# A change to a kernel

A Trainium2 kernel in Tile. Each change is traced through the code before it is run; then its result is given, and at the end why.

## The inputs

From the reference program:

~~~python
D_MODEL = 1024
BATCH = 1
SEQ = 512
DEPTH = 2
DEC_BATCH = 1
DEC_SEQ = 256
PAST_LEN = 128
GRID_W = 64
BLOCK = 128
HEAD_DIM = 64
MIX_WIDTH = D_MODEL
EPS = 1e-6
ROPE_THETA = 10000.0
A_HEADS = 4
A_KV = 2
WINDOW = 128
B_HEADS = 4
B_Q_RANK = 256
B_KV_RANK = 128
B_NOPE = 64
B_ROPE = 32
B_V = 64
C_HEADS = 4
C_KV = 2
D_HEADS = 4
D_QK = 32
D_V = 64
N_ALIBI = A_HEADS + D_HEADS
D_FF = 2816
CONV_W = 3
IN_SIZES = (
    A_HEADS * HEAD_DIM, A_KV * HEAD_DIM, A_KV * HEAD_DIM,
    B_Q_RANK, B_KV_RANK, B_ROPE,
    C_HEADS * HEAD_DIM, C_KV * HEAD_DIM, C_KV * HEAD_DIM,
    D_HEADS * 2 * D_QK, D_HEADS * 2 * D_QK, D_HEADS * D_V,
)
IN_WIDTH = sum(IN_SIZES)
kernel_name = "hybrid_parallel_heads_encoder"
_drawn_inputs = setup_inputs
def setup_inputs(seed: int = 0) -> dict:
    key = jax.random.key(seed)
    ks = jax.random.split(key, 24)
    f32 = jnp.float32
    L = DEPTH
    def nrm(k, shape, scale):
        return jax.random.normal(k, shape, f32) * scale
    def gain(k, shape):
        return 1.0 + 0.05 * jax.random.normal(k, shape, f32)
    return {
        "x_prompt": nrm(ks[0], (BATCH, SEQ, D_MODEL), 1.0),
        "x_sample": nrm(ks[1], (DEC_BATCH, DEC_SEQ, D_MODEL), 1.0),
        "g_attn": gain(ks[2], (L, D_MODEL)),
        "w_in": nrm(ks[3], (L, D_MODEL, IN_WIDTH), D_MODEL ** -0.5),
        "a_sink": nrm(ks[4], (L, A_HEADS), 0.5),
        "b_q_norm": gain(ks[5], (L, B_Q_RANK)),
        "b_w_q_up": nrm(ks[6], (L, B_Q_RANK, B_HEADS * (B_NOPE + B_ROPE)), B_Q_RANK ** -0.5),
        "b_kv_norm": gain(ks[7], (L, B_KV_RANK)),
        "b_w_kv_up": nrm(ks[8], (L, B_KV_RANK, B_HEADS * (B_NOPE + B_V)), B_KV_RANK ** -0.5),
        "c_q_norm": gain(ks[9], (L, HEAD_DIM)),
        "c_k_norm": gain(ks[10], (L, HEAD_DIM)),
        "d_lambda_q1": nrm(ks[11], (L, D_QK), 0.1),
        "d_lambda_k1": nrm(ks[12], (L, D_QK), 0.1),
        "d_lambda_q2": nrm(ks[13], (L, D_QK), 0.1),
        "d_lambda_k2": nrm(ks[14], (L, D_QK), 0.1),
        "d_sub_norm": gain(ks[15], (L, D_V)),
        "w_out": nrm(ks[16], (L, MIX_WIDTH, D_MODEL), MIX_WIDTH ** -0.5),
        "g_ffn": gain(ks[17], (L, D_MODEL)),
        "w_up": nrm(ks[18], (L, D_MODEL, 2 * D_FF), D_MODEL ** -0.5),
        "b_up": nrm(ks[19], (L, 2 * D_FF), 0.02),
        "conv_w": nrm(ks[20], (L, CONV_W, 2 * D_FF), CONV_W ** -0.5),
        "conv_b": nrm(ks[21], (L, 2 * D_FF), 0.02),
        "w_down": nrm(ks[22], (L, D_FF, D_MODEL), D_FF ** -0.5),
        "g_final": gain(ks[23], (D_MODEL,)),
    }
def setup_inputs(seed=0):
    import zlib
    import numpy as np
    out = dict(_drawn_inputs(seed))
    spreads = {}
    factors = {'a_sink': 6.299,
     'b_q_norm': 8.0,
     'b_kv_norm': 7.535,
     'c_q_norm': 8.0,
     'c_k_norm': 8.0,
     'd_lambda_k2': 3.559,
     'b_up': 2.81,
     'conv_b': 2.74}
    for name, (base, spread) in spreads.items():
        noise = np.random.default_rng([zlib.crc32(name.encode()), seed]).standard_normal(out[name].shape)
        drawn = base * np.exp(spread * noise) if base else spread * noise
        out[name] = jnp.asarray(drawn.astype(out[name].dtype))
    for name, factor in factors.items():
        out[name] = (out[name] * factor).astype(out[name].dtype)
    return out
~~~

## The kernel

This version passes the check below. Parts that the changes do not touch are left out, as marked.

~~~python
import math
from contextlib import ExitStack
import numpy as np
import concourse.bass as bass
from concourse import mybir
from concourse._compat import with_exitstack
F32 = mybir.dt.float32
F32R = mybir.dt.float32r
AF = mybir.ActivationFunctionType
ALU = mybir.AluOpType
AX = mybir.AxisListType
PSUM = bass.MemoryType.PSUM
DRAM = bass.MemoryType.DRAM
P = 128
L = 2
KT = 8
TP, TS = 512, 256
T = TP + TS
NT = T // P
SEQ = ((0, TP), (TP, TS))
FT = 22
EPS = 1e-6
NEG = -1.0e30
CHUNKS = ((0, 8), (8, 15), (15, 22))
TILES = {
    "bckv": 768, "bcq0": 512, "bcq1": 640, "ak": 256, "aq0": 0, "aq1": 128,
    "ck": 1184, "cq0": 928, "cq1": 1056, "dk0": 1696, "dq0": 1440, "dk1": 1824, "dq1": 1568,
}
TNAMES = list(TILES)
G_ATTN, G_FFN, BQN, BKVN, CQN, CKN, DSUB, SINK, LAM, BUP, CONVW, CONVB = (
    0, 8, 16, 18, 19, 20, 21, 22, 26, 154, 198, 330)
NPAR = 374
C_ID, C_BLK, C_ONE, C_DQS, C_AT, C_DT, C_KC, C_KS = 0, 128, 130, 131, 133, 517, 1413, 1541
NCON = 1669
WO_PARTS = ((6, 7), (0, 1, 4, 5, 2, 3))
WO_AT = [sum(len(q) for q in WO_PARTS[:i]) for i in range(len(WO_PARTS))]
RING, TMP_BUFS, P_BUFS, PT_BUFS, GH_BUFS = 32, 3, 9, 2, 9
MQ, W_BUFS = 0, 4
LAST_M = 4
WARM = 18
WSPLIT = 512
HOLD, HOLD_Y = 6, 3
ENG = {"xl": "pdd", "wl": "p", "ul": "ppd", "ssA": "p", "ssB": "ppd", "ssC": "ppd", "ssD": "p", "rot": "p",
       "rot2": "d", "cq": "d", "bl": "dpp", "ql": "p", "olD": "p", "ol": "pdd", "olz": "pd", "acc": "ddp",
       "rbc": "d", "pl": "d", "cmb": "d"}
WHOLD, DHOLD = (1, 3), (6, 7)
PLAN = """
dk0.s dq0.s dk1.s dk0.p dq0.p dq1.p dq1.s vd.0 1D0p vd.s ropec 1D0s 1D1p vd.1 1D1s 2D0p 2D0s
dk1.p 1D2p 2D1p 1D2s vac.s vac.0 ak.s 2D1s 1D3p ak.p aq0.p cv6.s 2D2p 2D2s 1A0p vac.1 aq0.s 1D3s
2D3p 1A0s 1A1p 1A1s aq1.p ck.s aq1.s cq0.s 1A2p 2A0p 1A2s 2A0s cq0.p 2A1p 2D3s 1A3s 1A3p ck.p
2A2p 2A3s cq1.p 1C0p 2A2s latkv.p 2C0p 1C0s cv0.p 2A1s cq1.s 1C1p latkv.s latq.s 2C0s 2A3p
latq.p vb.0 ropeb cv7.p 1C1s 2C1p vb.1 ropek ropeq.s vb.s ropeq.p 1C3s 2C1s 1C2p pq0.s cv1.s
pq0.p cv0.s 1C3p 2C3p pk0.p pq1.s cv1.p pk0.s 1C2s cv6.p 1B0p reload 1B0s pk1.s 2C2p 2C2s 1B1p
2B0p pq1.p cv4.s pk1.p cv7.s 1B1s w03.p w01.s w03.s w02.s 2C3s w05.s w07.s 1B2s w06.p 1B2p cv5.s
w07.p 1B3s w00.p 2B1p 2B0s 2B1s w00.s 2B2s 2B3s 1B3p cv2.s cv3.s w06.s 2B2p 2B3p w04.p w04.s
w02.p cv5.p cv3.p w05.p cv2.p w01.p cv4.p
"""
@with_exitstack
def encoder(ctx: ExitStack, tc, a, y):
    nc = tc.nc
    mq = nc.scalar if MQ else nc.sync
    act, dve, pool, pe = nc.scalar, nc.vector, nc.gpsimd, nc.tensor
    cp = ctx.enter_context(tc.tile_pool(name="cp", bufs=1))
    rp = ctx.enter_context(tc.tile_pool(name="rp", bufs=RING))
    wp = ctx.enter_context(tc.tile_pool(name="wp", bufs=W_BUFS))
    pp = ctx.enter_context(tc.tile_pool(name="pp", bufs=2))
    ps = ctx.enter_context(tc.tile_pool(name="ps", bufs=1, space=PSUM))
    dp = ctx.enter_context(tc.tile_pool(name="dp", bufs=1, space=DRAM))
    con = cp.tile([P, NCON], F32, name="con")
    ident = con[:, C_ID:C_ID + P]
    mhalf = cp.tile([P, 12], F32, name="mhalf")
    pool.memset(mhalf, -0.5)
    def bank(tag, bufs):
        return ps.tile([P, 512], F32, tag=tag, bufs=bufs, name=tag)
    def b_mm():
        return bank("mm", 2)
    def b_sc():
        return bank("sc", 2)
    def b_pt():
        return bank("pt", 2)
    def b_o():
        return bank("o", 1)
    def b_r():
        return bank("r", 1)
    def slot(nm, dtype=F32R):
        return rp.tile([P, T], dtype, tag="t", name=nm)
    def tmp(nm="tmp"):
        return pp.tile([P, T], F32, tag="tmp", bufs=TMP_BUFS, name=nm)
    def behind(later, earlier):
        tc.add_manual_dep(later.ins, earlier.ins.name,
                          mybir.DependencyInfo(mybir.DependencyClass.NoSync, mybir.DependencyReason.DATA),
                          reason="issue order")
    lane = {}
    def queue(*ins):
        for i in ins:
            e = i.ins.engine
            if e in lane:
                behind(i, lane[e])
            lane[e] = i
    turn = {}
    def eng(nm):
        i = turn[nm] = turn.get(nm, -1) + 1
        return {"d": dve, "p": pool, "a": act}[ENG[nm][i % len(ENG[nm])]]
    def lo(eng, out, src, hi):
        return eng.tensor_tensor(out, src, hi.bitcast(F32), op=ALU.subtract)
    def load_weights(src, n):
        raw = wp.tile([P, 1024], F32, tag="wraw", bufs=2, name="wraw")
        nc.sync.dma_start(out=raw[:, :n], in_=src)
        return raw
    def weights(src, n):
        raw = load_weights(src, n)
        h = wp.tile([P, 1024], F32R, tag="wh", name="wh")
        l = wp.tile([P, 1024], F32R, tag="wl", name="wl")
        act.activation(h[:, :n], raw[:, :n], AF.Copy)
        for c in range(0, n, WSPLIT):
            sl = slice(c, min(c + WSPLIT, n))
            lo(eng("wl"), l[:, sl], raw[:, sl], h[:, sl])
        return h, l
    def small_weights(src, n):
        raw = wp.tile([P, 1024], F32, tag="wraw", bufs=2, name="uraw")
        nc.sync.dma_start(out=raw[:, :n], in_=src)
        h = wp.tile([P, 256], F32R, tag="uh", bufs=2, name="uh")
        l = wp.tile([P, 256], F32R, tag="ul", bufs=2, name="ul")
        act.activation(h[:, :n], raw[:, :n], AF.Copy)
        lo(eng("ul"), l[:, :n], raw[:, :n], h[:, :n])
        return h, l
    def move(out, in_):
        mq.dma_start(out=out.bitcast(F32), in_=in_.bitcast(F32))
    def acc3(out, terms):
        first = None
        for i, ((ah, al), (bh, bl)) in enumerate(terms):
            m = pe.matmul(out, ah, bh, start=i == 0, stop=False)
            first = first or m
            pe.matmul(out, ah, bl, start=False, stop=False)
            pe.matmul(out, al, bh, start=False, stop=i == len(terms) - 1)
        return first
    def rstd(sqs, n, ncol, dim, banks=None):
        nt = n // P
        b1, b2 = banks or (b_r, b_r)
        s = b1()
        rhs = con[:, C_ONE:C_ONE + 1] if ncol == 1 else con[:, C_BLK:C_BLK + 2]
        for t in range(nt):
            for i, sq in enumerate(sqs):
                m1 = pe.matmul(s[:, t * ncol:(t + 1) * ncol], sq[:, t * P:(t + 1) * P], rhs,
                               start=i == 0, stop=i == len(sqs) - 1)
        out = spread(s, n, ncol, dim, b2)
        marks.insert(0, m1)
        return out
    def spread(s, n, ncol, dim, b2):
        nt = n // P
        r = pp.tile([P, 8], F32, tag="rst", bufs=4, name="rst")
        m = nt * ncol
        m3 = dve.tensor_scalar(r[:, :m], s[:, :m], 1.0 / dim, EPS, op0=ALU.mult, op1=ALU.add)
        pool.tensor_tensor(r[:, :m], r[:, :m], mhalf[:, :m], op=ALU.pow)
        out = b2()
        if ncol > 1:
            w = tmp("rbc")
            wide = w[:, :n].rearrange("p (c d) -> p c d", c=m)
            src = r[:, :m].unsqueeze(2).to_broadcast([P, m, P // ncol])
            e = eng("rbc")
            if e is act:
                act.activation(wide, src, AF.Copy)
            else:
                e.tensor_copy(wide, src)
        for t in range(nt):
            src = w[:, t * P:(t + 1) * P] if ncol > 1 else r[:, t:t + 1].to_broadcast([P, P])
            m2 = pe.transpose(out[:, t * P:(t + 1) * P], src, ident)
        marks[:] = [m2, m3]
        return out
    marks = []
    sums = {}
    normed = []
    def xsquare(x, k, si):
        off, n = SEQ[si]
        sl = slice(off, off + n)
        if "acc" not in sums:
            sums["acc"] = pp.tile([P, T], F32, tag="acc", bufs=1, name="acc")
        acc = sums["acc"]
        if si not in sums:
            sums[si] = [acc[:, sl]]
            act.activation(acc[:, sl], x[k][:, sl], AF.Square)
        else:
            sq = pp.tile([P, TP], F32, tag="ot", bufs=3, name="sq")
            act.activation(sq[:, :n], x[k][:, sl], AF.Square)
            i = eng("acc").tensor_tensor(acc[:, sl], acc[:, sl], sq[:, :n], op=ALU.add)
            if si == 0 and normed and k >= normed[0]:
                behind(i, normed[1])
    def xstat(si):
        r = rstd(sums.pop(si), SEQ[si][1], 1, KT * P, (b_r, b_sc))
        if not (0 in sums or 1 in sums):
            sums.clear()
            normed.clear()
        return r
    def xnorm(x, si, g, xh, xl, r=None, hold=None):
        off, n = SEQ[si]
        sl = slice(off, off + n)
        r = r or xstat(si)
        for k in range(KT):
            t = tmp("xt") if xh else slot("y", F32)
            i = dve.scalar_tensor_tensor(t[:, :n], x[k][:, sl], g[:, k:k + 1], r[:, :n], op0=ALU.mult, op1=ALU.mult)
            if hold and k >= hold[0]:
                behind(i, hold[1])
            if xh is None:
                nc.sync.dma_start(out=y[:, k * T + off:k * T + off + n], in_=t[:, :n])
            else:
                act.activation(xh[k][:, sl], t[:, :n], AF.Copy)
                lo(eng("xl"), xl[k][:, sl], t[:, :n], xh[k][:, sl])
        if si == 1:
            normed[:] = [HOLD, i]
    def pair_tiles(nm):
        h = [slot(f"{nm}h{k}") for k in range(KT)]
        l = [slot(f"{nm}l{k}") for k in range(KT)]
        return h, l
    def attention(l, x, par, sm, xin, loads, ready):
        lam_init = 0.8 - 0.6 * math.exp(-0.3 * l)
        def small(nm, n):
            return pp.tile([P, n], F32, tag=nm, bufs=1, name=nm)
        xh, xl = xin if xin else pair_tiles("x")
        g = par[:, G_ATTN:G_ATTN + KT]
        wcache = {}
        def wt(nm):
            if nm not in wcache:
                wcache[nm] = weights(a["w_in"][l, TNAMES.index(nm)], 1024)
            return wcache[nm]
        def proj(nm, si):
            h, lw = wt(nm)
            off, n = SEQ[si]
            out = b_mm()
            acc3(out[:, :n], [((h[:, k * P:(k + 1) * P], lw[:, k * P:(k + 1) * P]),
                               (xh[k][:, off:off + n], xl[k][:, off:off + n])) for k in range(KT)])
            return out
        def nat_weights(src, w):
            parts = []
            for k0, k1 in ((0, 3), (3, 6), (6, 8)) if w > 256 else ((0, 4), (4, 8)):
                parts.append((k0, weights(src[:, k0 * w:k1 * w], (k1 - k0) * w)))
            def at(k):
                k0, (h, lw) = [q for q in parts if q[0] <= k][-1]
                c = (k - k0) * w
                return h[:, c:c + w], lw[:, c:c + w]
            return at
        def nat(at, w, t):
            out = b_mm()
            sl = slice(t * P, (t + 1) * P)
            acc3(out[:, :w], [((xh[k][:, sl], xl[k][:, sl]), at(k)) for k in range(KT)])
            return out
        def v_split(vs, t, src):
            for i, v in enumerate(vs):
                s = src[:, 128 * i:128 * i + 128].rearrange("p (h d) -> p h d", h=2)
                act.activation(v[:, t, :, 0:64], s, AF.Copy)
                dve.tensor_tensor(v[:, t, :, 64:128], s, v[:, t, :, 0:64].bitcast(F32), op=ALU.subtract)
        def new_v1(nm):
            return [sm.tile([P, NT, 2, P], F32R, tag="v", bufs=4, name=nm)]
        def new_v(nm):
            return new_v1(nm + "0") + new_v1(nm + "1")
        def p_tile():
            return sm.tile([P, 512], F32, tag="p", bufs=P_BUFS, name="p")
        def stat(nm):
            return pp.tile([P, 4], F32, tag=nm, bufs=6, name=nm)
        def scale_rows(nm, t, r):
            e = eng(nm)
            if e is act:
                act.activation(t, t, AF.Copy, scale=r)
            else:
                e.tensor_scalar(t, t, r, 1.0, op0=ALU.mult, op1=ALU.mult)
        def turned(pt, w):
            ph = sm.tile([P, 512], F32R, tag="ph", bufs=PT_BUFS, name="ph")
            pl = sm.tile([P, 512], F32R, tag="pl", bufs=PT_BUFS, name="pl")
            act.activation(ph[:, :w], pt[:, :w], AF.Copy)
            if eng("pl") is dve:
                lo(dve, pl[:, :w], pt[:, :w], ph[:, :w])
            else:
                act.activation(pl[:, :w].bitcast(F32), pt[:, :w], AF.Copy)
                lo(pool, pl[:, :w], pl[:, :w].bitcast(F32), ph[:, :w])
            return ph, pl
        def pv(vt, hv, j, dst, si, probs):
# ... lines 276 to 307 left out
            ot = pp.tile([P, TP], F32, tag="ot", bufs=3, name="ot")
# ... lines 309 to 311 left out
        def score(out, mms, q0, k0, n):
            for i, (q, k) in enumerate(mms):
                pe.matmul(out, q[:, q0:q0 + P], k[:, k0:k0 + n], start=i == 0, stop=i == len(mms) - 1)
        def plain(nm, mms, si):
# ... lines 316 to 341 left out
            return probs
        def biased(jobs, escale, sink=None):
            mx, nm, s = stat("mx"), stat("nm"), stat("s")
            m = len(jobs)
# ... lines 346 to 359 left out
        def out_tile(m):
            if m not in o32:
                o32[m] = slot(f"o{m}", F32)
            return o32[m]
        a_q, a_k = {}, {}
        def halves(j):
            return slice(64 * j, 64 * j + 64), slice(64 - 64 * j, 128 - 64 * j)
        def dup_k(dst, j):
            r, q = halves(j)
            for t in dst:
                move(t[q, :], t[r, :])
        def a_proj_q(t, si, src):
            off, n = SEQ[si]
            sl = slice(off, off + n)
            for j in range(2):
                h = 2 * t + j
                if h not in a_q:
                    a_q[h] = slot(f"aq{h}")
                r, q = halves(j)
                scale = 0.125 * 2.0 ** (h + 1)
                act.activation(a_q[h][r, sl], src[r, :n], AF.Copy, scale=scale)
                dve.scalar_tensor_tensor(a_q[h][q, sl], src[r, :n], scale, a_q[h][r, sl].bitcast(F32),
                                         op0=ALU.mult, op1=ALU.subtract)
        def split_k(store, nm, si, src):
            off, n = SEQ[si]
            for j in range(2):
                first = j not in store
                if first:
                    store[j] = (slot(f"{nm}h{j}"), slot(f"{nm}l{j}"))
                r, _ = halves(j)
                kh, kl = store[j]
                act.activation(kh[r, off:off + n], src[r, :n], AF.Copy)
                lo(dve, kl[r, off:off + n], src[r, :n], kh[r, off:off + n])
                if not first:
                    dup_k((kh, kl), j)
        def gqa_mms(q, k):
            return [(q, part) for part in k]
        class AHead:
            def __init__(self, h):
                self.h = h
                self.probs = {}
            def prepare(self):
                pass
# ... lines 403 to 424 left out
            def second(self, si):
                h = self.h
                pv(v_a[0], h // 2, h % 2, out_tile(h // 2), si, self.probs[si])
        c_q, c_k = {}, {}
        rope = {}
        def load_rope(nm):
            t = sm.tile([P, 2, TP], F32, tag="rope", bufs=1, name="rope" + nm)
            nc.sync.dma_start(out=t, in_=a["rope_" + nm].rearrange("p (c t) -> p c t", c=2))
            rope[nm] = t
        SWAP = [(i + 16) % 32 for i in range(32)]
        def rotate(t, tab, n):
            u = tmp("rot")
            dve.stream_shuffle(u[:, :n], t[:, :n], SWAP)
            eng("rot").tensor_tensor(t[:, :n], t[:, :n], tab[:, 0, :n], op=ALU.mult)
            eng("rot2").tensor_tensor(u[:, :n], u[:, :n], tab[:, 1, :n], op=ALU.mult)
            dve.tensor_tensor(t[:, :n], t[:, :n], u[:, :n], op=ALU.add)
        def c_prep(src, n, gain):
            sq, t = tmp("csq"), tmp("ct")
            act.activation(sq[:, :n], src[:, :n], AF.Square)
            act.activation(t[:, :n], src[:, :n], AF.Copy, scale=gain)
            r = rstd([sq], n, 2, 64)
            rotate(t, rope["c"], n)
            dve.tensor_tensor(t[:, :n], t[:, :n], r[:, :n], op=ALU.mult)
            return t
        def c_proj_q(t, si, src):
            off, n = SEQ[si]
            z = c_prep(src, n, gcq)
            for j in range(2):
                h = 2 * t + j
                if h not in c_q:
                    c_q[h] = slot(f"cq{h}")
                r, q = halves(j)
                act.activation(c_q[h][r, off:off + n], z[r, :n], AF.Copy)
                lo(eng("cq"), c_q[h][q, off:off + n], z[r, :n], c_q[h][r, off:off + n])
        def c_proj_k(si, src):
            split_k(c_k, "ck", si, c_prep(src, SEQ[si][1], par[:, CKN:CKN + 1]))
        class CHead:
            def __init__(self, h):
                self.h = h
                self.probs = {}
            def prepare(self):
                pass
            def first(self, si):
                self.probs[si] = plain("ssC", gqa_mms(c_q[self.h], c_k[self.h // 2]), si)
            def second(self, si):
                h = self.h
                pv(v_c[0], h // 2, h % 2, out_tile(4 + h // 2), si, self.probs[si])
        BSC = 96.0 ** -0.5
        b_lat, b_st = {}, {}
        def b_norm(names, srcs, gain, si):
            off, n = SEQ[si]
            sqs, ts = [], []
            for i, src in enumerate(srcs):
                sq, t = tmp("bsq"), tmp("bt")
                act.activation(sq[:, :n], src[:, :n], AF.Square)
                act.activation(t[:, :n], src[:, :n], AF.Copy, scale=gain[:, i:i + 1])
                sqs.append(sq)
                ts.append(t)
            r = rstd(sqs, n, 1, P * len(srcs))
            for nm, t in zip(names, ts):
                if nm not in b_lat:
                    b_lat[nm] = (slot(nm + "h"), slot(nm + "l"))
                h, lw = b_lat[nm]
                dve.tensor_tensor(t[:, :n], t[:, :n], r[:, :n], op=ALU.mult)
                act.activation(h[:, off:off + n], t[:, :n], AF.Copy)
                lo(eng("bl"), lw[:, off:off + n], t[:, :n], h[:, off:off + n])
        def up(w, names, si):
            off, n = SEQ[si]
            out = b_mm()
            wh, wl = w
            terms = []
            for i, nm in enumerate(names):
                h, lw = b_lat[nm]
                c = slice(i * P, (i + 1) * P)
                terms.append(((wh[:, c], wl[:, c]), (h[:, off:off + n], lw[:, off:off + n])))
            acc3(out[:, :n], terms)
            return out
        def up_q(t):
            return small_weights(a["w_qup"][l, t], 256)
        def b_rope_q(si):
            if "q" not in bst:
                bst["q"] = (slot("qrh"), slot("qrl"))
                bst["qw"] = up_q(2)
            qh, ql = bst["q"]
            off, n = SEQ[si]
            src = up(bst["qw"], ("q0", "q1"), si)
            t = tmp("qr")
            act.activation(t[:, :n], src[:, :n], AF.Copy, scale=BSC)
            rotate(t, rope["b"], n)
            act.activation(qh[:, off:off + n], t[:, :n], AF.Copy)
            lo(eng("ql"), ql[:, off:off + n], t[:, :n], qh[:, off:off + n])
        def b_rope_k(kr):
            u = pp.tile([P, NT, 32], F32, tag="kru", bufs=1, name="kru")
            kc = con[:, C_KC:C_KC + 128].rearrange("p (t d) -> p t d", t=4)
            ks = con[:, C_KS:C_KS + 128].rearrange("p (t d) -> p t d", t=4)
            for t0, t1 in ((0, 4), (4, 6)):
                m = t1 - t0
                dve.tensor_tensor(u[:, t0:t1, 0:16], kr[:, t0:t1, 16:32], ks[:, :m, 0:16], op=ALU.mult)
                dve.tensor_tensor(u[:, t0:t1, 16:32], kr[:, t0:t1, 0:16], ks[:, :m, 16:32], op=ALU.mult)
                dve.tensor_tensor(kr[:, t0:t1, :], kr[:, t0:t1, :], kc[:, :m, :], op=ALU.mult)
            dve.tensor_tensor(kr, kr, u, op=ALU.add)
            out = slot("krs")
            for si, (off, n) in enumerate(SEQ):
                pt = b_r()
                for t in range(n // P):
                    pe.transpose(pt[:32, t * P:(t + 1) * P], kr[:, off // P + t, :], ident)
                act.activation(out[0:32, off:off + n], pt[:32, :n], AF.Copy)
                lo(dve, out[32:64, off:off + n], pt[:32, :n], out[0:32, off:off + n])
            return out
        def b_pair(what, t, si):
            names, scale = (("kv",), 1.0) if what == "k" else (("q0", "q1"), BSC)
            first = (what, t) not in bst
            if first:
# ... lines 538 to 544 left out
            for j in range(2):
                hi, lw = b_st[what, 2 * t + j]
                r, _ = halves(j)
                act.activation(hi[0:64, sl], src[r, :n], AF.Copy, scale=scale)
                dve.scalar_tensor_tensor(lw[0:64, sl], src[r, :n], scale, hi[0:64, sl].bitcast(F32),
                                         op0=ALU.mult, op1=ALU.subtract)
            if first:
                return
            for j in range(2):
                h = 2 * t + j
                hi, lw = b_st[what, h]
                if what == "k":
                    move(hi[64:96, :], bst["k"][0:32, :])
                    move(lw[64:96, :], bst["k"][32:64, :])
                else:
                    move(hi[64:96, :], bst["q"][0][32 * h:32 * h + 32, :])
                    move(lw[64:96, :], bst["q"][1][32 * h:32 * h + 32, :])
        def b_values(w, t):
            out = b_mm()
            h, lw = b_lat["kv"]
            sl = slice(t * P, (t + 1) * P)
            acc3(out[:, :256], [((h[:, sl], lw[:, sl]), (w[0][:, :256], w[1][:, :256]))])
            v_split(v_b, t, out)
        class BHead:
            def __init__(self, h):
                self.h = h
                self.probs = {}
            def prepare(self):
                pass
            def first(self, si):
                (qh, ql), (kh, kl) = b_st["q", self.h], b_st["k", self.h]
                self.probs[si] = plain("ssB", [(qh[:96, :], kh[:96, :]), (qh[:96, :], kl[:96, :]), (ql[:96, :], kh[:96, :])],
                                       si)
            def second(self, si):
                h = self.h
                pv(v_b[h // 2], h % 2, h % 2, out_tile(2 + h // 2), si, self.probs[si])
        d_hl, d_st = {}, {}
        def d_parts(what, t):
            if (what, t) not in d_hl:
                d_hl[what, t] = (slot("dh"), slot("dl"))
            return d_hl[what, t]
        def d_stack(what, t):
            h, lw = d_hl[what, t]
            for j in range(4):
                st = d_st[what, 4 * t + j] = slot(f"d{what}{4 * t + j}")
                for i, part in enumerate((h, lw, h) if what == "q" else (h, h, lw)):
                    move(st[32 * i:32 * i + 32, :], part[32 * j:32 * j + 32, :])
        def d_proj(what, t, si, src):
            off, n = SEQ[si]
            sl = slice(off, off + n)
            first = (what, t) not in d_hl
            h, lw = d_parts(what, t)
            if what == "q":
                sc = con[:, C_DQS + t:C_DQS + t + 1]
                act.activation(h[:, sl], src[:, :n], AF.Copy, scale=sc)
                dve.scalar_tensor_tensor(lw[:, sl], src[:, :n], sc, h[:, sl].bitcast(F32),
                                         op0=ALU.mult, op1=ALU.subtract)
            else:
                act.activation(h[:, sl], src[:, :n], AF.Copy)
                lo(dve, lw[:, sl], src[:, :n], h[:, sl])
            if not first:
                d_stack(what, t)
        class DHead:
            def __init__(self, h):
                self.h = h
                self.probs = {}
            def prepare(self):
                self.st = {(what, m): d_st[what, 2 * self.h + m][:96, :] for m in range(2) for what in "qk"}
            def first(self, si):
                h = self.h
                off, n = SEQ[si]
                nt = n // P
                probs = []
                pq = (p_tile(), p_tile()) if si else None
                for g in range(0, nt, 2):
                    jobs = []
                    for m in range(2):
                        for i in (g, g + 1):
                            u = 384 - i * P
                            p = pq[m][:, i * n:(i + 1) * n] if si else p_tile()
                            jobs.append(([(self.st["q", m], self.st["k", m])], off + i * P, off, n, p,
                                         con[:, C_DT + u:C_DT + u + n]))
                    _, s = biased(jobs, 2.0 ** -(5 + h))
                    dve.reciprocal(s, s)
                    dve.tensor_scalar(s[:, 2:4], s[:, 2:4], nlam, None, op0=ALU.mult)
                    for i in range(2):
                        p, p2 = jobs[i][4], jobs[2 + i][4]
                        scale_rows("ssD", p, s[:, i:i + 1])
                        eng("cmb").scalar_tensor_tensor(p, p2, s[:, 2 + i:3 + i], p, op0=ALU.mult, op1=ALU.add)
                        probs.append((p, 0, n))
                self.probs[si] = probs
            def second(self, si):
                h = self.h
                pv(v_d[h // 2], h % 2, h % 2, out_tile(6 + h // 2), si, self.probs[si])
        def start():
            rx = pp.tile([P, T], F32, tag="acc", bufs=1, name="rx")
            span = [slice(o, o + n) for o, n in SEQ]
            sums, rs = {}, {}
            def hi(si, k):
                queue(act.activation(xh[k][:, span[si]], x[k][:, span[si]], AF.Copy, scale=g[:, k:k + 1]))
            def low(si, k):
                queue(dve.scalar_tensor_tensor(xl[k][:, span[si]], x[k][:, span[si]], g[:, k:k + 1],
                                               xh[k][:, span[si]].bitcast(F32), op0=ALU.mult, op1=ALU.subtract))
            def square(si, k, e):
                n = SEQ[si][1]
                sq = pp.tile([P, TP], F32, tag="ot", bufs=3, name="sq")
                src = x[k][:, span[si]]
                queue(act.activation(sq[:, :n], src, AF.Square) if e is act else
                      dve.tensor_tensor(sq[:, :n], src, src, op=ALU.mult))
                return sq
            def add(si, sq):
                if si not in sums:
                    sums[si] = (b_r(), [])
                s, i = sums[si]
                i.append(sq)
                nt = SEQ[si][1] // P
                for t in range(nt):
                    queue(pe.matmul(s[:, t:t + 1], sq[:, t * P:(t + 1) * P], con[:, C_ONE:C_ONE + 1],
                                    start=len(i) == 1 and t == 0, stop=len(i) == KT and t == nt - 1))
            def scale(si):
                r = rs[si] = spread(sums[si][0], SEQ[si][1], 1, KT * P, b_sc)
                queue(*marks)
                return r
            def keep(si):
                queue(act.activation(rx[:, span[si]], rs[si][:, :SEQ[si][1]], AF.Copy))
            raw = {}
            def load(nm):
                raw[nm] = load_weights(a["w_in"][l, TNAMES.index(nm)], 1024)
            def whi(nm):
                wcache[nm] = (wp.tile([P, 1024], F32R, tag="wh", name="wh"), wp.tile([P, 1024], F32R, tag="wl", name="wl"))
                queue(act.activation(wcache[nm][0], raw[nm], AF.Copy))
            def wlo(nm, *engines):
                h, lw = wcache[nm]
                for i, e in enumerate(engines):
                    c = slice(512 * i, 512 * i + 512)
                    queue(lo(e, lw[:, c], raw[nm][:, c], h[:, c]))
            def project(nm, si, each=lambda k: None):
                h, lw = wcache[nm]
                out = b_mm()[:, :SEQ[si][1]]
                for k in range(KT):
                    c = slice(k * P, (k + 1) * P)
                    queue(pe.matmul(out, h[:, c], xh[k][:, span[si]], start=k == 0, stop=False),
                          pe.matmul(out, h[:, c], xl[k][:, span[si]], start=False, stop=False),
                          pe.matmul(out, lw[:, c], xh[k][:, span[si]], start=False, stop=k == KT - 1))
                    each(k)
                return out
            def evict(nm, si, src):
                what, t = nm[1], int(nm[2])
                h, lw = d_parts(what, t)
                n = SEQ[si][1]
                z = tmp("dx")
                if what == "q":
                    i = dve.scalar_tensor_tensor(z[:, :n], src, con[:, C_DQS + t:C_DQS + t + 1], rx[:, span[si]],
                                                 op0=ALU.mult, op1=ALU.mult)
                else:
                    i = dve.tensor_tensor(z[:, :n], src, rx[:, span[si]], op=ALU.mult)
                queue(i)
                yield
                queue(act.activation(h[:, span[si]], z[:, :n], AF.Copy))
                yield
                queue(lo(dve, lw[:, span[si]], z[:, :n], h[:, span[si]]))
                gone.append((nm, si))
                yield
            gone = []
            load("dk0")
            load("dq0")
            loads()
            load("dk1")
            load("dq1")
            for k in range(KT):
                hi(1, k)
                low(1, k)
            sq = [square(1, k, e) for k, e in ((0, act), (1, dve), (2, act))]
            whi("dk0")
            for k, e in ((3, dve), (4, act), (5, dve), (6, act), (7, dve)):
                add(1, sq.pop(0))
                sq.append(square(1, k, e))
            for q in sq:
                add(1, q)
            wlo("dk0", pool, dve)
            whi("dq0")
            scale(1)
            hi(0, 0)
            sq = [square(0, 0, act)]
            wlo("dq0", dve, dve)
            keep(1)
            low(0, 0)
            e0 = evict("dk0", 1, project("dk0", 1))
            hi(0, 1)
            sq.append(square(0, 1, act))
            next(e0)
            low(0, 1)
            next(e0)
            e1 = evict("dq0", 1, project("dq0", 1))
            hi(0, 2)
            next(e0)
            low(0, 2)
            next(e1)
            hi(0, 3)
            next(e1)
            low(0, 3)
            next(e1)
            for k in range(4, KT):
                hi(0, k)
                low(0, k)
            whi("dk1")
            wlo("dk1", dve, dve)
            def each(k):
                if k < KT - 2:
                    sq.append(square(0, k + 2, act))
                add(0, sq[k])
            e0 = evict("dk0", 0, project("dk0", 0, each))
            whi("dq1")
            wlo("dq1", dve, dve)
            scale(0)
            keep(0)
            e1 = evict("dk1", 1, project("dk1", 1))
            for e in (e0, e1, e0, e1, e0, e1):
                next(e)
            e0 = evict("dq1", 1, project("dq1", 1))
            for e in (e0, e0, e0):
                next(e)
            lane.clear()
            xnorm(x, 1, g, xh, xl, rs[1])
            for nm in ("dq0", "dq1"):
                for _ in evict(nm, 0, project(nm, 0)):
                    pass
            lane.clear()
            xnorm(x, 0, g, xh, xl, rs[0])
            for nm in ("dk0", "dq0", "dk1", "dq1"):
                if (nm, 0) in gone:
                    d_stack(nm[1], int(nm[2]))
            return [f"{nm}.{'ps'[si]}" for nm, si in gone]
        done = []
        if not xin:
            done = start()
        else:
            xnorm(x, 0, g, xh, xl)
        nsink = small("nsink", 4)
        dve.tensor_scalar(nsink, par[:, SINK:SINK + 4], -1.0, None, op0=ALU.mult)
        lam = small("lam", 2)
        lt = small("lt", 32)
        for i in range(2):
            c = LAM + 64 * i
            dve.tensor_tensor_reduce(lt, par[:, c:c + 32], par[:, c + 32:c + 64], 1.0, 0.0,
                                     ALU.mult, ALU.add, accum_out=lam[:, i:i + 1])
        act.activation(lam, lam, AF.Exp)
        nlam = small("nlam", 1)
        dve.tensor_scalar(nlam, lam[:, 1:2], -lam_init, None, op0=ALU.add)
        dve.tensor_tensor(nlam, nlam, lam[:, 0:1], op=ALU.subtract)
        gsub = small("gsub", 1)
        dve.tensor_scalar(gsub, par[:, DSUB:DSUB + 1], 1.0 - lam_init, None, op0=ALU.mult)
        gcq = small("gcq", 1)
        dve.tensor_scalar(gcq, par[:, CQN:CQN + 1], 0.125, None, op0=ALU.mult)
        if not xin:
            nc.sync.dma_start(out=con[:, C_AT:], in_=a["con"][:, C_AT:])
        if l:
            xd = dp.tile([P, KT * T], F32, tag="xd", bufs=1, name="xd")
            for k in range(KT):
                nc.sync.dma_start(out=xd[:, k * T:(k + 1) * T], in_=x[k])
        else:
            xd = a["x"]
        kr = pp.tile([P, NT, 32], F32, tag="kr", bufs=1, name="kr")
        v_a, v_b, v_c, v_d = [], [], [], []
        nat_w, bst, xn, oh, ol = {}, {}, [], {}, {}
        def values_ac(ts):
            if "ac" not in nat_w:
                nat_w["ac"] = nat_weights(a["w_n1"][l], 288)
                v_a.extend(new_v1("va"))
                v_c.extend(new_v1("vc"))
            for t in ts:
                src = nat(nat_w["ac"], 288, t)
                v_split((v_a[0], v_c[0]), t, src)
                act.activation(kr[:, t, :], src[:, 256:288], AF.Copy)
        def values_d(ts):
            if "d" not in nat_w:
                nat_w["d"] = nat_weights(a["w_n2"][l], 256)
                v_d.extend(new_v("vd"))
            for t in ts:
                v_split(v_d, t, nat(nat_w["d"], 256, t))
        def latent_kv(si):
            b_norm(("kv",), [proj("bckv", si)], par[:, BKVN:BKVN + 1], si)
        def latent_q(si):
            b_norm(("q0", "q1"), [proj("bcq0", si), proj("bcq1", si)], par[:, BQN:BQN + 2], si)
        def convert(m, si):
# ... lines 830 to 834 left out
            if m >= 6:
                sq, t = tmp("dsq"), tmp("dt")
                act.activation(sq[:, :n], src, AF.Square)
                r = rstd([sq], n, 2, 64)
                dve.scalar_tensor_tensor(t[:, :n], src, gsub, r[:, :n], op0=ALU.mult, op1=ALU.mult)
                src = t[:, :n]
            act.activation(oh[m][:, sl], src, AF.Copy)
            lo(eng("olz" if m in WO_PARTS[-1][-1:] else "olD" if m >= 6 else "ol"), ol[m][:, sl], src, oh[m][:, sl])
        def values_b(ts):
            if not v_b:
                v_b.extend(new_v("vb"))
                bst["vw"] = small_weights(a["w_kvup"][l][:, 256:512], 256)
            for t in ts:
                b_values(bst["vw"], t)
        def rope_k():
            bst["k"] = b_rope_k(kr)
        def reload():
            for k in range(KT):
                t = slot(f"x{k}", F32)
                nc.sync.dma_start(out=t, in_=xd[:, k * T:(k + 1) * T])
                xn.append(t)
        def wout(part, m, si):
            ks = WO_PARTS[part]
            nk = len(ks)
            per = KT // nk if nk in (1, 2, 4) else 1
            if (part, m // per) not in wo_w:
# ... lines 861 to 863 left out
            off, n = SEQ[si]
            out = (b_pt if part == len(WO_PARTS) - 1 and m % 2 else b_mm)()
            terms = []
            for i, k in enumerate(ks):
                c = (m % per * nk + i) * P
                terms.append(((wh[:, c:c + P], wl[:, c:c + P]), (oh[k][:, off:off + n], ol[k][:, off:off + n])))
            i = acc3(out[:, :n], terms)
            if part == len(WO_PARTS) - 1 and si == 0 and m in WHOLD and len(marks) > 0:
                behind(i, marks[WHOLD.index(m)])
            dve.tensor_tensor(xn[m][:, off:off + n], out[:, :n], xn[m][:, off:off + n], op=ALU.add)
        heads = {}
        for h in range(4):
            heads[f"A{h}"], heads[f"B{h}"], heads[f"C{h}"], heads[f"D{h}"] = AHead(h), BHead(h), CHead(h), DHead(h)
        wo_w = {}
        def run(nm, fn, *args):
            return lambda si: fn(*args, si, proj(nm, si))
        steps = {
            "ak": run("ak", split_k, a_k, "ak"), "aq0": run("aq0", a_proj_q, 0), "aq1": run("aq1", a_proj_q, 1),
            "ck": run("ck", c_proj_k), "cq0": run("cq0", c_proj_q, 0), "cq1": run("cq1", c_proj_q, 1),
            "dk0": run("dk0", d_proj, "k", 0), "dk1": run("dk1", d_proj, "k", 1),
            "dq0": run("dq0", d_proj, "q", 0), "dq1": run("dq1", d_proj, "q", 1),
            "latkv": latent_kv, "latq": latent_q, "ropeq": b_rope_q,
            "pk0": lambda si: b_pair("k", 0, si), "pk1": lambda si: b_pair("k", 1, si),
            "pq0": lambda si: b_pair("q", 0, si), "pq1": lambda si: b_pair("q", 1, si),
        }
        for m in range(KT):
            steps[f"cv{m}"] = lambda si, m=m: convert(m, si)
            for part in range(len(WO_PARTS) - 1):
                steps[f"w{part}{m}"] = lambda si, part=part, m=m: wout(part, m, si)
        tiles = {"0": (0, 1), "1": (2, 3), "s": (4, 5)}
        values = {"vac": values_ac, "vd": values_d, "vb": values_b}
        whole = {"ropec": lambda: load_rope("c"), "ropeb": lambda: load_rope("b"), "ropek": rope_k, "reload": reload}
        for tok in PLAN.split():
# ... lines 897 to 913 left out
            else:
                for q in "ps".index(si),:
                    steps[nm](q)
        last = len(WO_PARTS) - 1
        e = KT - LAST_M
        for m, si in [(m, si) for m in range(e) for si in (1, 0)] + [(m, si) for si in (1, 0) for m in range(e, KT)]:
            wout(last, m, si)
            xsquare(xn, m, si)
            if (m, si) == (KT - 1, 1):
                u = ready(xn)
        return xn, u
    def mlp(l, x, par, mp, u, ready):
        xh, xl = u
        g = par[:, G_FFN:G_FFN + KT]
        xnorm(x, 0, g, xh, xl)
        def upw(col):
            return weights(a["w_up"][l, col], 1024)
        tiles, bufs = {}, {}
        def up(col, si):
            if col not in tiles:
                tiles[col] = upw(col)
                hb = mp.tile([P, T + 3], F32, tag="hb", bufs=3, name="hb")
                bufs[col] = hb
                for c in (0, TP + 1, T + 2):
                    pool.memset(hb[:, c:c + 1], 0.0)
            w, hb = tiles[col], bufs[col]
            off, n = SEQ[si]
            out = b_mm() if si == 0 else b_pt()
            acc3(out[:, :n], [((w[0][:, k * P:(k + 1) * P], w[1][:, k * P:(k + 1) * P]),
                               (xh[k][:, off:off + n], xl[k][:, off:off + n])) for k in range(KT)])
            act.activation(hb[:, 1 + off + si:1 + off + si + n], out[:, :n], AF.Identity,
                           bias=par[:, BUP + col:BUP + col + 1])
        def conv(col):
            hb = bufs[col]
            t = mp.tile([P, T + 1], F32, tag="cv", bufs=4, name="cv")
            w = CONVW + 3 * col
            act.activation(t, hb[:, 1:T + 2], AF.Identity, bias=par[:, CONVB + col:CONVB + col + 1],
                           scale=par[:, w + 1:w + 2])
            dve.scalar_tensor_tensor(t, hb[:, 0:T + 1], par[:, w:w + 1], t, op0=ALU.mult, op1=ALU.add)
            dve.scalar_tensor_tensor(t, hb[:, 2:T + 3], par[:, w + 2:w + 3], t, op0=ALU.mult, op1=ALU.add)
            return t
        seq = [(c, 1) for c in (0, FT, 1)] + [(c, 0) for c in (0, FT, 1)] + [(FT + 1, 0), (FT + 1, 1)]
        seq += [(c, si) for i in range(2, FT) for c in (i, FT + i) for si in (0, 1)]
        def ff(i):
            while seq and not (i in tiles and FT + i in tiles and (i, 0) not in seq and (i, 1) not in seq
                               and (FT + i, 0) not in seq and (FT + i, 1) not in seq):
                up(*seq.pop(0))
            ta = conv(i)
            tb = conv(FT + i)
            act.activation(ta, ta, AF.Silu)
            dve.tensor_tensor(ta, ta, tb, op=ALU.mult)
            gh = mp.tile([P, T], F32R, tag="gh", bufs=GH_BUFS, name="gh")
            gl = slot("gl")
            act.activation(gh[:, :TP], ta[:, :TP], AF.Copy)
            act.activation(gh[:, TP:], ta[:, TP + 1:], AF.Copy)
            lo(dve, gl[:, :TP], ta[:, :TP], gh[:, :TP])
            lo(dve, gl[:, TP:], ta[:, TP + 1:], gh[:, TP:])
            return gh, gl
        def down(gs, f0, f1):
            last = f1 == FT
            order = [(m, si) for m in range(KT) for si in (0, 1)]
            if last:
# ... lines 976 to 1011 left out
    def norm_sample(nm, l, col):
        def go(x):
            h, lw = pair_tiles(nm)
            xnorm(x, 1, par[l][:, col:col + KT], h, lw)
            return h, lw
        return go
    x = [slot(f"x{k}", F32) for k in range(KT)]
    par = {}
    def warm(n):
        if n:
            w = b_mm()
            for _ in range(n):
                pe.matmul(w, zero[:, :P], zero[:, :512], start=True, stop=True)
    def load_par(l, q=nc.sync):
        par[l] = cp.tile([P, NPAR], F32, tag="par", bufs=1, name="par")
        q.dma_start(out=par[l], in_=a["par"][l])
    def load_x(si):
        off, n = SEQ[si]
        for k in range(KT):
            nc.sync.dma_start(out=x[k][:, off:off + n], in_=a["x"][:, k * T + off:k * T + off + n])
    def more_loads():
        load_x(0)
    zero = rp.tile([P, 2 * T], mybir.dt.bfloat16, tag="t", name="zero")
# ... lines 1035 to 1040 left out
    gf = cp.tile([P, KT], F32, name="gf")
    nc.sync.dma_start(out=gf, in_=a["gfin"])
    def next_norm(l):
        def go(x):
            if l == L:
                return [xstat(0)]
            load_par(l)
            return norm_sample("x", l, G_ATTN)(x)
        return go
    for l in range(L):
        with tc.tile_pool(name="at", bufs=1, reuse_waits="tile") as sm:
            x, u = attention(l, x, par[l], sm, xin, more_loads, norm_sample("u", l, G_FFN))
        with tc.tile_pool(name="ml", bufs=1, reuse_waits="tile") as mp:
            xin = mlp(l, x, par[l], mp, u, next_norm(l + 1))
    rs = xstat(1)
    xnorm(x, 0, gf, None, None, xin[0], (HOLD_Y, marks[2]))
    xnorm(x, 1, gf, None, None, rs)
def _constants():
    f = np.float32
    con = np.zeros((P, NCON), f)
# ... lines 1061 to 1073 left out
    def cs(ps):
        ang = (ps[:, None] * inv[None, :]).astype(f)
        return np.cos(ang).astype(f), np.sin(ang).astype(f)
# ... lines 1077 to 1079 left out
    b = np.stack([np.tile(np.concatenate([c, c], 1).T, (4, 1)), np.tile(np.concatenate([-s, s], 1).T, (4, 1))], 1)
# ... lines 1081 to 1085 left out
def _tiles(w, cols):
    k = w.shape[0] // P
    return np.stack([w[:, c:c + P].reshape(k, P, P).transpose(1, 0, 2).reshape(P, k * P) for c in cols])
def _rows(w):
    k = w.shape[0] // P
    return w.reshape(k, P, -1).transpose(1, 0, 2).reshape(P, -1)
def _pack(i):
# ... lines 1093 to 1111 left out
    def col(v):
        return v.reshape(-1, P).T
    def rep(v):
        return np.broadcast_to(v.reshape(1, -1), (P, v.size))
    par = []
    for l in range(L):
        cw = i["conv_w"][l].reshape(3, 44, P).transpose(2, 1, 0).reshape(P, 132)
        lam = np.concatenate([i["d_lambda_q1"][l], i["d_lambda_k1"][l], i["d_lambda_q2"][l], i["d_lambda_k2"][l]])
        par.append(np.concatenate([
            col(i["g_attn"][l]), col(i["g_ffn"][l]), col(i["b_q_norm"][l]), col(i["b_kv_norm"][l]),
            col(np.tile(i["c_q_norm"][l], 2)), col(np.tile(i["c_k_norm"][l], 2)), col(np.tile(i["d_sub_norm"][l], 2)),
# ... lines 1123 to 1127 left out
def kernel(**inputs):
# ... lines 1129 to 1133 left out
    aps = {n: nc.dram_tensor(n, v.shape, mybir.dt.from_np(v.dtype), kind="ExternalInput").ap()
           for n, v in arrays.items()}
    y = nc.dram_tensor("y", (P, KT * T), F32, kind="ExternalOutput").ap()
# ... lines 1137 to 1142 left out
~~~

## The check

Each version is built for the chip and then run in the instruction-level simulator with its race detector on. The run must end, and the outputs must be finite and agree with the reference within bounds. A version can fail by a data race, a semaphore race, a deadlock, NaN or inf, wrong values, a read of memory that it has not written, or a refusal by the build. The simulator fills memory that was never written with NaN and refuses most reads of bytes that still belong to an earlier tile. Tile gives a tile its slot at its first write; tiles of one tag take their slots in the order in which the code first writes them, while other ready work may be reordered; a deadlock over slots is found when the kernel is built.

## Change 1, to the kernel above

~~~diff
--- before.py
+++ after.py
@@ -37,7 +37,7 @@
 RING, TMP_BUFS, P_BUFS, PT_BUFS, GH_BUFS = 32, 3, 9, 2, 9
 MQ, W_BUFS = 0, 4
 LAST_M = 4
-WARM = 18
+WARM = 26
 WSPLIT = 512
 HOLD, HOLD_Y = 6, 3
 ENG = {"xl": "pdd", "wl": "p", "ul": "ppd", "ssA": "p", "ssB": "ppd", "ssC": "ppd", "ssD": "p", "rot": "p",
@@ -652,17 +652,15 @@
                 queue(act.activation(sq[:, :n], src, AF.Square) if e is act else
                       dve.tensor_tensor(sq[:, :n], src, src, op=ALU.mult))
                 return sq
-            def add(si, sq):
+            def total(si, sq, k, last):
                 if si not in sums:
-                    sums[si] = (b_r(), [])
-                s, i = sums[si]
-                i.append(sq)
+                    sums[si] = b_r()
                 nt = SEQ[si][1] // P
                 for t in range(nt):
-                    queue(pe.matmul(s[:, t:t + 1], sq[:, t * P:(t + 1) * P], con[:, C_ONE:C_ONE + 1],
-                                    start=len(i) == 1 and t == 0, stop=len(i) == KT and t == nt - 1))
+                    queue(pe.matmul(sums[si][:, t:t + 1], sq[:, t * P:(t + 1) * P], con[:, C_ONE:C_ONE + 1],
+                                    start=k + t == 0, stop=k == last and t == nt - 1))
             def scale(si):
-                r = rs[si] = spread(sums[si][0], SEQ[si][1], 1, KT * P, b_sc)
+                r = rs[si] = spread(sums[si], SEQ[si][1], 1, KT * P, b_sc)
                 queue(*marks)
                 return r
             def keep(si):
@@ -716,54 +714,57 @@
                 low(1, k)
             sq = [square(1, k, e) for k, e in ((0, act), (1, dve), (2, act))]
             whi("dk0")
-            for k, e in ((3, dve), (4, act), (5, dve), (6, act), (7, dve)):
-                add(1, sq.pop(0))
-                sq.append(square(1, k, e))
-            for q in sq:
-                add(1, q)
-            wlo("dk0", pool, dve)
-            whi("dq0")
+            def each(k):
+                total(1, sq[k], k, KT - 1)
+                if k + 3 < KT:
+                    sq.append(square(1, k + 3, act if k % 2 else dve))
+                if k == 1:
+                    wlo("dk0", pool, dve)
+                if k == 3:
+                    whi("dq0")
+            ok0 = project("dk0", 1, each)
+            wlo("dq0", dve, dve)
+            oq0 = project("dq0", 1)
+            acc = tmp("accp")
+            def pair(k):
+                hi(0, k)
+                if k:
+                    s = square(0, k, act)
+                else:
+                    queue(act.activation(acc[:, :TP], x[0][:, span[0]], AF.Square))
+                low(0, k)
+                if k:
+                    queue(dve.tensor_tensor(acc[:, :TP], acc[:, :TP], s, op=ALU.add))
+            for k in range(3):
+                pair(k)
             scale(1)
-            hi(0, 0)
-            sq = [square(0, 0, act)]
-            wlo("dq0", dve, dve)
             keep(1)
-            low(0, 0)
-            e0 = evict("dk0", 1, project("dk0", 1))
-            hi(0, 1)
-            sq.append(square(0, 1, act))
+            e0, e1 = evict("dk0", 1, ok0), evict("dq0", 1, oq0)
             next(e0)
-            low(0, 1)
+            pair(3)
             next(e0)
-            e1 = evict("dq0", 1, project("dq0", 1))
-            hi(0, 2)
+            next(e1)
+            pair(4)
             next(e0)
-            low(0, 2)
             next(e1)
-            hi(0, 3)
+            pair(5)
             next(e1)
-            low(0, 3)
-            next(e1)
-            for k in range(4, KT):
-                hi(0, k)
-                low(0, k)
+            pair(6)
+            pair(7)
             whi("dk1")
             wlo("dk1", dve, dve)
-            def each(k):
-                if k < KT - 2:
-                    sq.append(square(0, k + 2, act))
-                add(0, sq[k])
-            e0 = evict("dk0", 0, project("dk0", 0, each))
+            ok0 = project("dk0", 0)
+            total(0, acc, 0, 0)
             whi("dq1")
+            ok1 = project("dk1", 1)
+            scale(0)
             wlo("dq1", dve, dve)
-            scale(0)
             keep(0)
-            e1 = evict("dk1", 1, project("dk1", 1))
+            e0, e1 = evict("dk0", 0, ok0), evict("dk1", 1, ok1)
             for e in (e0, e1, e0, e1, e0, e1):
                 next(e)
-            e0 = evict("dq1", 1, project("dq1", 1))
-            for e in (e0, e0, e0):
-                next(e)
+            for _ in evict("dq1", 1, project("dq1", 1)):
+                pass
             lane.clear()
             xnorm(x, 1, g, xh, xl, rs[1])
             for nm in ("dq0", "dq1"):
~~~

### Trace

1. The diff in order, without judgement.
- `WARM = 26`: warm-up count; its call site is in omitted lines.
- `add` becomes `total(si, sq, k, last)`: bank `r`, columns `s[:, t]`, with new start/stop conditions.
- `scale` passes `sums[si]` directly.
- Sample squares now run from an `each` callback inside `project("dk0", 1, each)`. `wlo("dk0", ...)` and `whi("dq0")` also move into that callback. Tags are `ot` (3), `wh`/`wl` (4) and bank `mm` (2).
- `oq0` is projected before `scale(1)`.
- Prompt squares now accumulate in `acc = tmp("accp")` (tag `tmp`, 3 slots), through `pair`.
- The prompt total is one call, `total(0, acc, 0, 0)`, and the evictions are regrouped.

2. `WARM`. If it feeds `warm(n)`, each trip is `pe.matmul(w, zero[:, :P], zero[:, :512], start=True, stop=True)` into one bank, so more trips rewrite the same bytes. The call is left out, and nothing printed ties another meaning to the constant.

3. `total`, sample: `nt` = 2.
- At k=0, t=0 `start` is `0+0 == 0`, true. At k=0, t=1 it is false.
- The Trainium skill's PSUM page says that a first matmul clears the bits of the whole bank in the written quadrants. Column 1 is then overwritten at k=0 and accumulated from k=1.
- At k=7, t=1 `stop` is true. These are the same groups as the old `len(i) == 1 and t == 0`.
- The `dk0` group interleaved with it sits in an `mm` bank, so the two starts cannot clear each other's bits.

4. `total`, prompt: `nt` = 4, k = last = 0. Start comes at t=0 and stop at t=3, each column is written once, and `acc` already holds the sum over all eight k. Bank `r` has one slot. Its previous tile is `sums[1]`, last read by the `tensor_scalar` in `spread` under `scale(1)`, which is traced earlier. This closes.

5. Squares of the sample.
- Initial: sq[0] act, sq[1] dve, sq[2] act.
- `each(0)`: `total(1, sq[0], 0, 7)`, then square 3 on dve.
- `each(1)`: total of sq[1], then square 4 on act.
- `each(4)`: square 7 on dve. `each(5..7)` add totals only.
- Square k+3 takes the fourth-next `ot` slot, whose reader `total(k)` is traced just before it. No index is missing.

6. Does `project("dk0", 1, each)` find its operands written? `whi("dk0")` runs before it and does `wcache[nm] = (wp.tile(... tag="wh"), wp.tile(... tag="wl"))`, but its only instruction is `queue(act.activation(wcache[nm][0], raw[nm], AF.Copy))`. The high tile is written and the low tile is only named. The only writer of the low tile is `wlo`: `queue(lo(e, lw[:, c], raw[nm][:, c], h[:, c]))`.

7. Loop of `project`, by hand.
- Trip k=0, c = 0:128: matmul `h` by `xh`, matmul `h` by `xl`, then `pe.matmul(out, lw[:, c], xh[k][:, span[si]], ...)`, which reads `lw[:, 0:128]`. Only after this comes `each(0)`, and its `if k == 1` is false.
- Trip k=1, c = 128:256: the third matmul reads `lw[:, 128:256]`. Then `each(1)` runs `wlo("dk0", pool, dve)`: GpSimd writes columns 0:512 and VectorE writes 512:1024.
- Trip k=2 reads 256:384, now written. Trip k=7 reads 896:1024, also written.
So the stationary operands of trips 0 and 1 are 256 columns of a tile that no earlier instruction wrote.

8. Could Tile reorder the write in front of the reads? Dependencies come from the access history in code order. With the read first, the later write of the same bytes is a write-after-read, so `wlo` must follow the matmuls. The `queue` edges do not help either: `lane` is per engine, and they put the k=0 matmuls early on TensorE. Is there an older writer of this tile? `dk0` is the first name put in `wcache`, and `load("dk0")` fills only `wraw`. The old code had `wlo("dk0", pool, dve)` ahead of `project("dk0", 1)`. Nothing closes the question: the read has no producer, and the tile has no slot yet, since a slot comes at the first write.

9. `dq0`: `whi` comes at k=3 and `wlo("dq0", dve, dve)` runs before `project("dq0", 1)`. For `dk1`, `whi` and `wlo` come before its `project`. For `dq1`, `whi` is followed by `wlo` after `scale(0)`, and the projection is later still. These three close; only `dk0` is reversed.

10. `pair`: k=0 writes `acc[:, :TP]` by a Square ACTIVATE. k=1..7 each write an `ot` tile, and VectorE adds it from SBUF to SBUF, legal operands. `loads()` filled the prompt half of `x` earlier in the code. `acc` and the two `dx` tiles fill the three `tmp` slots. The next `dx` comes after `total(0, acc, 0, 0)`, the last read of `acc`, so no slot cycle forms.

11. Banks and generators. `ok0` and `oq0` hold both `mm` banks until the first `next` of each, which comes after `keep(1)`. That chain needs only banks `r` and `sc`. The next projection, `project("dk0", 0)`, is traced after both evictions have read. Each sample generator gets three `next` calls, so `gone` receives all its entries. `project("dq1", 1)` follows the reads of the prompt `ok0` and of `ok1`.

12. Weighing. The reordered statistics, banks and slots hold. One fault is certain on every schedule: the low-half matmuls of `dk0` at k=0 and k=1 read `lw` before `wlo` has written it. It is met at the first real projection. If the builder lets the read through, the bytes hold NaN, which would spread only after the read. A refusal or a stall over the slotless tile is a less direct alternative. The forecast is a read of memory never written.

Verdict before the run: it reads memory that it has not written, or goes out of bounds (chance of passing: 3 in 100).

### Result

The version read memory that it had not written, or went out of bounds.

~~~text
RuntimeError: Attempt to read data for sbuf tensor wl_184 (id: 44) accessed memory that's uninitialized
~~~

## Trying a fix

Steps 6 and 7 found it. The message's `wl_184` fits the `wl` tile of `dk0`, whose stationary slices trips 0 and 1 read unwritten. The repair must trace `wlo("dk0", pool, dve)` after `whi("dk0")` and before `project("dk0", 1, each)`; the other three names already keep that order.

~~~diff
--- before.py
+++ after.py
@@ -715,10 +715,9 @@
             sq = [square(1, k, e) for k, e in ((0, act), (1, dve), (2, act))]
             whi("dk0")
+            wlo("dk0", pool, dve)
             def each(k):
                 total(1, sq[k], k, KT - 1)
                 if k + 3 < KT:
                     sq.append(square(1, k + 3, act if k % 2 else dve))
-                if k == 1:
-                    wlo("dk0", pool, dve)
                 if k == 3:
                     whi("dq0")
~~~

Both halves of the low tile now have a producer before trip 0, and the interleaved totals, squares and early `dq0` projection stay. On VectorE the half only moves ahead of squares 3 and 5, and it waits on nothing but `whi("dk0")`, so no queue cycle is added. No tile or slot is added. A second fault in the regrouped prompt sums or evictions could still have been hidden, though their slots and banks count out; a pass is likely. Chance of passing: 88 in 100.

The patched version passed the check.

The run confirms that one early `wlo` suffices for `dk0`; no chip ran the patched version. It cures the fault and keeps the callback for totals, squares and `whi("dq0")`, giving up only the late place of `wlo`. The forecast has it moving "ahead of squares 3 and 5". Square 5 comes in `each(2)`, already behind it, so only square 3 is passed. Its half also follows square 1 in the VectorE queue, not `whi("dk0")` alone. The "must" of the try is too strict for that half: VectorE writes columns 512:1024, which trip 4 is the first to read, so only the GpSimd half had to come before the projection.

## Why change 1 failed

The rule comes from the code and the message: a matmul operand must be written, in trace order, before the matmul that reads it. Naming a tile writes nothing, and a write traced later only waits for the read. Before the change, `wlo("dk0", pool, dve)` stood ahead of `project("dk0", 1)`, which protected these reads.

A chip would be harmed: two of the eight low-part terms would multiply leftover SBUF bytes (not run).

The trace in hindsight. The cause was found. Steps 6, 7 and 8 decided it and hold.

Step 2 rested on the left-out call of `warm`. Step 5 miscounts in "fourth-next `ot` slot": the tag has three slots, so square k+3 takes the slot of square k, and its conclusion about the reader `total(k)` stands. The first result settles the open doubt of step 12: the builder let the read through, and the simulator refused it. That run ended at this read and settled nothing about the values or races of `pair`, the banks and the generators, though the build had already found no deadlock over slots. The patched version leaves those lines as the change wrote them, and its pass agrees with steps 3 to 5 and 9 to 11, which expected no fault there.

To carry over. When the write of an operand is moved into a per-trip callback of the loop that reads it, check whether the callback runs before or after the read in the first trips, and that allocating the tile is not taken for writing it.
